# A change to a kernel

A Trainium2 kernel in raw Bass for eight cores. Each change is traced through the code before it is run; then its result is given, and at the end why.

## The inputs

From the reference program:

~~~python
D_MODEL = 1024
BATCH = 4
SEQ = 8192
DEPTH = 1
GLA_HEADS = 4
GLA_DV = D_MODEL // GLA_HEADS
GLA_DK = GLA_DV // 2
GLA_RANK = 16
GLA_TAU = 16.0
GLA_CHUNK = 64
SWA_HD = 64
SWA_HEADS = D_MODEL // SWA_HD
SWA_KV_HEADS = 2
SWA_WINDOW = 128
ROPE_DIM = SWA_HD // 4
ROPE_THETA = 500000.0
D_FF = 2816
CONV_W = 3
N_BRANCH = 2
LN_EPS = 1e-5
RMS_EPS = 1e-6
ALPHA = (2.0 * DEPTH) ** 0.25
BETA = (8.0 * DEPTH) ** -0.25
N_MOD = 6
SPLITS = (
    GLA_HEADS * GLA_DK,
    GLA_HEADS * GLA_DK,
    GLA_HEADS * GLA_DV,
    GLA_HEADS * GLA_DV,
    GLA_RANK,
    SWA_HEADS * SWA_HD,
    SWA_KV_HEADS * SWA_HD,
    SWA_KV_HEADS * SWA_HD,
    N_BRANCH * D_MODEL,
)
D_IN = sum(SPLITS)
SPLIT_POINTS = tuple(int(v) for v in np.cumsum(SPLITS)[:-1])
def setup_inputs(seed: int = 0) -> dict:
    key = jax.random.key(seed)
    ks = jax.random.split(key, 20)
    f32 = jnp.float32
    L, D = DEPTH, D_MODEL
    nrm = lambda k, shape, s: jax.random.normal(k, shape, f32) * s
    return {
        "x": nrm(ks[0], (BATCH, SEQ, D), 1.0),
        "c": nrm(ks[1], (BATCH, D), 1.0),
        "positions": jnp.broadcast_to(jnp.arange(SEQ, dtype=jnp.int32), (BATCH, SEQ)),
        "w_ada": nrm(ks[2], (L, D, N_MOD * D), 0.5 * D ** -0.5),
        "b_ada": nrm(ks[3], (L, N_MOD * D), 0.01),
        "w_in": nrm(ks[4], (L, D, D_IN), D ** -0.5),
        "gla_w_lr": nrm(ks[5], (L, GLA_RANK, GLA_HEADS * GLA_DK), GLA_RANK ** -0.5),
        "gla_b_lr": nrm(ks[6], (L, GLA_HEADS * GLA_DK), 0.01),
        "gla_norm_g": 1.0 + nrm(ks[7], (L, GLA_DV), 0.01),
        "swa_sinks": nrm(ks[8], (L, SWA_HEADS), 1.0),
        "w_o": nrm(ks[9], (L, D, D), BETA * D ** -0.5),
        "ln1_g": 1.0 + nrm(ks[10], (L, D), 0.01),
        "ln1_b": nrm(ks[11], (L, D), 0.01),
        "w_up": nrm(ks[12], (L, D, 2 * D_FF), D ** -0.5),
        "conv_w": nrm(ks[13], (L, CONV_W, 2 * D_FF), CONV_W ** -0.5),
        "conv_b": nrm(ks[14], (L, 2 * D_FF), 0.01),
        "w_down": nrm(ks[15], (L, D_FF, D), BETA * D_FF ** -0.5),
        "ln2_g": 1.0 + nrm(ks[16], (L, D), 0.01),
        "ln2_b": nrm(ks[17], (L, D), 0.01),
    }
~~~

## The kernel

This version passes the check below. Parts that the changes do not touch are left out, as marked.

~~~python
import numpy as np
from contextlib import ExitStack
import concourse.bass as bass
import concourse.mybir as mybir
from concourse.bass_utils import run_bass_kernel_spmd
F32 = mybir.dt.float32
BF16 = mybir.dt.bfloat16
I32 = mybir.dt.int32
AF = mybir.ActivationFunctionType
ALU = mybir.AluOpType
D = 1024
KC = 8
DFF = 2816
NUP = 44
# ... lines 15 to 22 left out
NPRE = 31
NSUB = 33
NTILE = 8
GROUPS = [list(range(i, min(i + 4, NPRE))) for i in range(0, NPRE, 4)]
NG = len(GROUPS)
# ... lines 28 to 30 left out
class Sig:
    def __init__(self, nc, st, name):
        self.sem = st.enter_context(nc.semaphore(name))
        self.n = 0
        self.value = {}
    def up(self, *event):
        self.n += 1
        self.value[event] = self.n
        return 1
    def landed(self, *event):
        self.n += 16
        self.value[event] = self.n
        return 16
    def of(self, *event):
        return self.value[event] if self.counted else 1
# ... lines 46 to 51 left out
class Region:
    def __init__(self, nc, start, end):
        self.nc, self.at, self.end = nc, start, end
    def put(self, name, shape, dt=F32):
        size = int(np.prod(shape[1:])) * (2 if dt == BF16 else 4)
        start = self.at
# ... lines 58 to 64 stand in the diff
        if g == NG:
# ... lines 66 to 91 stand in the diff
        runs = {"s": s, "t": s - 1, "w": s - 2, "n": s + 1}
        out += [(name, runs[run], a) for name, run, a in step if 0 <= runs[run] < NSUB]
    return out
PE_STEP = [("lra", "s", 0), ("kv", "s", 0), ("sc", "t", 0), ("wo", "w", 0), ("wo", "w", 1), ("sc", "t", 1), ("v", "s", 0), ("kqT", "t", 0), ("z", "s", 0),
# ... lines 96 to 98 left out
ACT_STEP = [("lra", "s", 0), ("kv", "s", 0), ("sc", "t", 0), ("v", "s", 0), ("sc", "t", 1), ("kqT", "t", 0), ("z", "s", 0), ("v", "s", 1), ("ln1", "w", 0),
            ("sc", "t", 2), ("qb", "s", 0), ("qb", "s", 1), ("D", "s", 0), ("sc", "t", 3), ("o", "t", 0), ("ln", "n", 0), ("r", "s", 0), ("r", "s", 1),
            ("swaT", "s", 0), ("ga", "s", 0), ("ga", "s", 1), ("xT", "n", 0), ("gb", "s", 0), ("gb", "s", 1), ("y", "t", 0)]
DVE_STEP = [("sc", "t", 0), ("kv", "s", 0), ("wo", "w", 0), ("wo", "w", 1), ("sc", "t", 1), ("ln1", "w", 0), ("A", "t", 0), ("z", "s", 0), ("U", "t", 0),
# ... lines 103 to 122 stand in the diff
def build():
    nc = bass.Bass("TRN2", target_bir_lowering=False)
    def din(name, shape, dt=F32):
        return nc.dram_tensor(name, list(shape), dt, kind="ExternalInput").ap()
    def dscr(name, shape, dt=BF16):
        return nc.dram_tensor(name, list(shape), dt, kind="Internal").ap()
# ... lines 129 to 140 left out
    ln_rows_d = din("ln_rows", [4, D])
# ... lines 142 to 154 left out
    with st:
        def sig(name):
            return Sig(nc, st, name)
# ... lines 158 to 164 left out
        w_o = wreg.put("w_o_sb", [128, KC, D], BF16)
# ... lines 166 to 168 left out
        c_start = ident_at - 11040
# ... lines 170 to 186 left out
        kT = creg.put("kT", [128, 2, 128], BF16)
# ... lines 188 to 191 left out
        mv = creg.put("mv", [128, 8, 2])
        rn = creg.put("rn", [128, 8, 3])
# ... lines 194 to 205 left out
        eps_ln, eps_rms, one_col, mhalf = small[:, 0:1], small[:, 1:2], small[:, 2:3], small[:, 3:4]
# ... lines 207 to 212 left out
        qtm = r2.put("qtm", [128, 16, 64], BF16)
# ... lines 214 to 218 left out
        ln_bc = r2.put("ln_bc", [128, 2, D])
        P = r2.put("P", [128, 16, 128], BF16)
        T = r2.put("T", [128, 4, 256], BF16)
# ... lines 222 to 228 left out
        kqT = r2.put("kqT", [128, 8, 128], BF16)
        sil = r2.put("sil", [128, D], BF16)
        RA = r2.put("RA", [128, D], BF16)
        SB = r2.put("SB", [128, D], BF16)
        qT = r2.put("qT", [128, 8, 128], BF16)
        U = r2.put("U", [128, 4, 256])
# ... lines 235 to 239 left out
        ktm = r2.put("ktm", [128, 128], BF16)
        ybf = Region(nc, p2_at, early_end).put("ybf", [128, D], BF16)
        yT = Region(nc, kqT_at, c_start).put("yT", [128, KC, 128], BF16)
        gate1 = Region(nc, gate1_at, c_start).put("gate1", [128, D])
        stage = [ya, tb]
# ... lines 245 to 253 left out
        hp_at = r1.at
# ... lines 255 to 257 left out
        G = r1.put("G", [128, 4, D])
        r1 = Region(nc, hTp_at, c_start)
# ... lines 260 to 267 stand in the diff
        posi = al.put("posi", [128, NSUB + 1], I32)
# ... lines 269 to 287 left out
        acc = [r3.put("acc%d" % i, [128, 512]) for i in range(5)]
# ... lines 289 to 293 left out
        edge = r3.put("edge", [128, NUP, 2])
# ... lines 295 to 300 left out
        w_col = {("k", 0): 272, ("q", 0): 784, ("v", 0): 1296, ("v", 1): 1808, ("qb", 0): 2320, ("qb", 1): 2832, ("r", 0): 3344, ("r", 1): 3856,
                 ("ga", 0): 4368, ("ga", 1): 4880, ("gb", 0): 5392, ("gb", 1): 5904}
# ... lines 303 to 311 stand in the diff
        ln3s = [k for k in norms3 if k[0] == "ln"]
# ... lines 313 to 319 left out
        aidx = {key: i for i, key in enumerate(acc_uses)}
        d_cst, d_cb, d_flag, d_ccol, d_wlr, d_gn, d_sink, d_pos, d_sc1, d_sh1, d_bcol, d_lnbc, d_gate1, d_wsm, d_c3, d_mod3, d_cast_up, d_cast_down = (
# ... lines 322 to 328 left out
        d_stage = [sig("d_stage%d" % i) for i in range(2)]
# ... lines 330 to 334 left out
        p_pre, p_mix, p_ffn = sig("p_pre"), sig("p_mix"), sig("p_ffn")
        a_silc, a_trig, a_xn, a_hTp, a_lraP, a_z, a_w, a_kTM, a_GT, a_U, a_hT, a_lra, a_v, a_kv, a_qtm, a_kqT, a_P, a_es, a_E, a_e, a_sq, \
            a_rms, a_qT, a_kT, a_sil, a_RA, a_SB, a_yT, a_h2T, a_halo, a_acc, a_gelu, a_norm = (
            sig("a_" + n) for n in ("silc", "trig", "xn", "hTp", "lraP", "z", "w", "kTM", "GT", "U", "hT", "lra", "v", "kv", "qtm", "kqT", "P",
                "es", "E", "e", "sq", "rms", "qT", "kT", "sil", "RA", "SB", "yT", "h2T", "halo", "acc", "gelu", "norm"))
        v_c, v_sc, v_ang, v_row, v_one, v_stat, v_hTp, v_ls, v_scan, v_tot, v_kout, v_s0, v_G, v_Gb, v_GT, v_hT, v_ropek, v_ropeq, v_cp, v_m, v_AT, v_U, \
# ... lines 341 to 348 stand in the diff
        sigs += list(d_w.values())
# ... lines 350 to 360 left out
        def sync_program(sy):
            def const(s, dst, src):
                sy.dma_start(out=dst, in_=src).then_inc(s.sem, s.landed())
            def load_x(m):
                src = x_main[m * 128:(m + 1) * 128, :] if m >= 0 else x_pre[(m + NPRE) * 128:(m + NPRE + 1) * 128, :]
                if m >= 4:
                    sy.wait_ge(d_xo[xslot(m - 4)].sem, d_xo[xslot(m - 4)].of(m - 4))
                elif m - 4 >= -NPRE:
                    sy.wait_ge(a_xn.sem, a_xn.of(m - 4))
                sy.dma_start(out=xr[xslot(m)][:, :], in_=src).then_inc(d_x[xslot(m)].sem, d_x[xslot(m)].landed(m))
            def load_rowb(i):
                v, hh = ADA[i]
                sy.dma_start(out=rowb[i % 2][:, :], in_=b_ada_d[:, v * D + hh * 512:v * D + hh * 512 + 512]).then_inc(
                    d_rowb[i % 2].sem, d_rowb[i % 2].landed(i))
            def row(i):
                v, hh = ADA[i]
                sy.wait_ge(v_row.sem, v_row.of(i))
                sy.dma_start(out=s_rows[v:v + 1, hh * 512:hh * 512 + 512], in_=rowb[i % 2][:, :]).then_inc(
                    d_rowo[i % 2].sem, d_rowo[i % 2].landed(i))
                if i + 2 < 12:
                    sy.wait_ge(d_rowo[i % 2].sem, d_rowo[i % 2].of(i))
                    load_rowb(i + 2)
# ... lines 383 to 405 left out
            sy.wait_ge(p_mix.sem, p_mix.of("kv", -1))
            for i in range(2):
                sy.wait_ge(d_rowo[i].sem, d_rowo[i].of(10 + i))
            const(d_sc1, sc1row[:, :], s_rows[1:2, :].partition_broadcast(128))
            const(d_sh1, sh1row[:, :], s_rows[0:1, :].partition_broadcast(128))
# ... lines 411 to 422 stand in the diff
            for s in range(NSUB + 2):
                if s == NSUB:
                    sy.wait_ge(d_cast_up.sem, d_cast_up.of(7))
                    for j in range(11):
                        key = up_key[j]
                        sy.wait_ge(p_mix.sem, p_mix.of(key[0], NSUB - 1, key[1]))
                        sy.dma_start(out=w_up[j][:, :, :], in_=s_up.rearrange("(k p) c -> p k c", p=128)[:, :, j * 512:(j + 1) * 512]).then_inc(
                            d_wup[j].sem, d_wup[j].landed())
# ... lines 431 to 437 left out
            def load_xa(i, s):
                k = lidx3[("ln", i, s)]
                if k >= 2:
                    sy.wait_ge(a_xn.sem, a_xn.of(*ln3s[k - 2][1:]))
                r0 = 128 + i * 512 + s * 128 if i >= 0 else 0
                sy.wait_ge(d_xo[xslot(r0 // 128)].sem, d_xo[xslot(r0 // 128)].of(r0 // 128))
                sy.dma_start(out=xas[k % 2][:, :], in_=s_x1[r0:r0 + 128, :]).then_inc(d_xa[k % 2].sem, d_xa[k % 2].landed(i, s))
            def load_xb(i, s):
                k = 4 * i + s
                if k >= 2:
                    u = k - 2
                    sy.wait_ge(d_out[k % 2].sem, d_out[k % 2].of(u // 4, u % 4))
                r0 = 128 + k * 128
                sy.dma_start(out=xbs[k % 2][:, :], in_=s_x1[r0:r0 + 128, :]).then_inc(d_xb[k % 2].sem, d_xb[k % 2].landed(i, s))
# ... lines 452 to 481 left out
        def tensor_program(te):
            rings = {"a": (0, 1, 2, 3), "k": (4, 5, 6, 7), "proj": (0, 1, 2), "att": (3, 4, 5, 6, 7), "up": (0, 1, 2, 3), "down": (4, 5), "xt": (6, 7)}
            turn, freed = {}, {}
            def take(ring, use, s, *event):
                i = turn.get(ring, 0)
                turn[ring] = i + 1
                b = rings[ring][i % len(rings[ring])]
                if b in freed:
                    s0, event0 = freed[b]
                    te.wait_ge(s0.sem, s0.of(*event0))
                freed[b] = (s, event)
                bank_of[use] = b
                return banks[b]
            def done(m, s, *event):
                m.then_inc(s.sem, s.up(*event))
            def row(i):
                bk = take("a", ("row", i), v_row, i)
                te.wait_ge(d_w[slab_key[i]].sem, d_w[slab_key[i]].of("ada", i))
                for kc in range(KC):
                    m = te.matmul(bk[0:1, :], lhsT=sc_bf[:, kc:kc + 1], rhs=w512[slab_key[i]][:, kc, :], start=(kc == 0), stop=(kc == KC - 1))
                done(m, p_pre, "row", i)
# ... lines 503 to 530 left out
            def pre_k(g, h):
# ... lines 532 to 538 left out
            def pre_kT(g, i):
                subs = range(2 * i, min(2 * i + 2, len(GROUPS[g])))
                bkb = take("a", ("pkT", g, i), a_kTM, g, i)[:, :].bitcast(BF16)
                te.wait_ge(v_kout.sem, v_kout.of(g, 3))
# ... lines 543 to 546 left out
            def pre_G(g, i):
                h, half = i // 2, i % 2
# ... lines 549 to 555 left out
            def kvlast(g, a):
                bk = take("a", ("kv", -1), v_ropek, -1)
                for kc in range(KC):
                    m = te.matmul(bk[:, 0:256], lhsT=hTp[:, kc, 256:384], rhs=w_sm[:, kc, 16:272], start=(kc == 0), stop=(kc == KC - 1))
                done(m, p_mix, "kv", -1)
            def GT_(g, h):
                bkb = take("a", ("GT", h), *((a_GT, h) if h % 2 == 0 else (v_GT, h)))[:, :].bitcast(BF16)
                te.wait_ge(v_Gb.sem, v_Gb.of(h))
                for kc in range(KC):
                    m = te.transpose(bkb[:, kc * 128:(kc + 1) * 128], Gb[:, h, kc * 128:(kc + 1) * 128], ident_bf[:, :])
                done(m, p_pre, "GT", h)
            def S_(g, h):
                bk = take("a", ("S", h), a_U, h)
                s0 = a_GT if h % 2 == 0 else v_GT
                te.wait_ge(s0.sem, s0.of(h))
                if h % 2 == 0:
                    te.wait_ge(d_w[("v", h // 2)].sem, d_w[("v", h // 2)].of())
# ... lines 573 to 576 left out
            def mod(g, a):
# ... lines 578 to 583 left out
                                          start=(kc == 0), stop=(kc == KC - 1))
# ... lines 585 to 604 stand in the diff
                    m = te.matmul(bk[:, 0:rhs.shape[2]], lhsT=hTs[s % 2][:, kc, :], rhs=rhs[:, kc, :], start=(kc == 0), stop=(kc == KC - 1))
                done(m, p_mix, *use)
            def have_w(s, key):
                if s == 0:
                    te.wait_ge(d_w[key].sem, d_w[key].of())
            def lra(s, a):
                bk = take("proj", ("lra", s), a_lra, s)
                te.wait_ge(a_hT.sem, a_hT.of(s))
                te.wait_ge(v_hT.sem, v_hT.of(s))
# ... lines 614 to 616 left out
            def kv(s, a):
                proj(("kv", s), s, w_sm[:, :, 16:272], v_ropek, s)
            def z(s, a):
                bk = take("proj", ("z", s), v_ls, s)
                te.wait_ge(a_lra.sem, a_lra.of(s))
                done(te.matmul(bk[:, :], lhsT=lraT[:, :], rhs=w_lr[:, :], start=True, stop=True), p_mix, "z", s)
            def v(s, j):
                proj(("v", s, j), s, w512[("v", j)], a_v, s, j)
            def qb(s, j):
                have_w(s, ("qb", j))
                proj(("qb", s, j), s, w512[("qb", j)], v_ropeq, s, j)
# ... lines 628 to 635 left out
            def ga(s, j):
                have_w(s, ("ga", j))
                proj(("ga", s, j), s, w512[("ga", j)], a_RA, s, j)
            def gb(s, j):
                have_w(s, ("gb", j))
                proj(("gb", s, j), s, w512[("gb", j)], a_SB, s, j)
            def D_(s, a):
# ... lines 643 to 649 left out
            def kqT_(t, a):
# ... lines 651 to 710 left out
            def swaT(s, a):
                if s >= 0:
                    bkb = take("att", ("qT", s), a_qT, s)[:, :].bitcast(BF16)
                    te.wait_ge(g_qtm.sem, g_qtm.of(s))
# ... lines 715 to 719 left out
                te.wait_ge(g_ktm.sem, g_ktm.of(s))
                done(te.transpose(bkb[:, 0:128], ktm[:, :], ident_bf[:, :]), p_mix, "kT", s)
            def y(t, a):
                bkb = take("att", ("y", t), a_yT, t)[:, :].bitcast(BF16)
                te.wait_ge(g_y.sem, g_y.of(t))
# ... lines 725 to 727 left out
            def wo(t, j):
                bk = take("att", ("wo", t, j), v_x, t, j)
                te.wait_ge(a_yT.sem, a_yT.of(t))
                if t == 0 and j == 0:
                    te.wait_ge(g_wo.sem, g_wo.of(KC - 1))
# ... lines 733 to 742 stand in the diff
                bkb = take("xt", ("xT3", i, s), *((a_h2T, i, s) if s % 2 == 0 else (v_h2T, i, s)))[:, :].bitcast(BF16)
# ... lines 744 to 757 left out
            def up(i, p):
                if p == 0:
                    te.wait_ge(a_h2T.sem, a_h2T.of(i, 2))
# ... lines 761 to 767 stand in the diff
                    done(m, p_ffn, "up", i, p, e)
            def down(i, g):
                s, half = g // 2, g % 2
                bk = take("down", ("down", i, g), v_dn, i, g, "psum")
                for kk in range(22):
                    if i == 0 and g == 0 and kk in (0, 8, 16):
                        te.wait_ge(d_wdn[kk // 8].sem, d_wdn[kk // 8].of())
                    if g == 0:
                        te.wait_ge(g_f.sem, g_f.of(i, kk))
                    m = te.matmul(bk[:, :], lhsT=fbuf[:, kk, s * 128:(s + 1) * 128], rhs=w_down[:, kk, half * 512:(half + 1) * 512],
                                  start=(kk == 0), stop=(kk == 21))
                done(m, p_ffn, "down", i, g)
            units = {"xT": xT3, "halo": halo_, "up": up, "down": down}
# ... lines 781 to 783 left out
        def scalar_program(ac):
# ... lines 785 to 787 left out
            def after(s, *event):
                ac.wait_ge(s.sem, s.of(*event))
            def act(out, in_, func, s, *event, **kw):
                ac.activation(out=out, in_=in_, func=func, **kw).then_inc(s.sem, s.up(*event))
# ... lines 792 to 837 left out
            def pre_k(g, h):
# ... lines 839 to 844 left out
            def pre_kT(g, i):
# ... lines 846 to 850 left out
            def GT_(g, h):
                bkb = full(p_pre, ("GT", h), "GT", h)[:, :].bitcast(BF16).rearrange("p (k f) -> p k f", k=KC)
                act(GT[:, h, :, :], bkb, AF.Copy, a_GT, h)
            def S_(g, h):
                bk = full(p_pre, ("S", h), "S", h)
                act(U[:, h, :], bk[:, 0:256], AF.Copy, a_U, h)
            def kv(s, a):
                bk = full(p_mix, ("kv", s), "kv", s)
                if s < 0:
                    after(g_init, "vb")
                else:
                    if s >= 2:
                        after(p_mix, "pv", s - 2, 1)
                    after(p_mix, "kT", s - 1)
# ... lines 865 to 881 stand in the diff
                if n == 0:
                    after(v_one, "col")
                if n >= 2:
                    after(p_mix, "gb", n - 2, 1)
                for kc in range(4):
                    act(hTs[n % 2][:, kc, :], bkb[:, kc * 128:(kc + 1) * 128], AF.Identity, a_hT, *((n,) if kc == 3 else (n, kc)),
                        scale=modcol[:, 1, kc:kc + 1], bias=modcol[:, 0, kc:kc + 1])
            def lra(s, a):
# ... lines 890 to 902 left out
            def v(s, j):
# ... lines 904 to 909 stand in the diff
                if t:
                    after(p_mix, "o", t - 1, 1)
                act(kqT[:, :, :], bkb, AF.Copy, a_kqT, t)
            def sc(t, u):
# ... lines 914 to 925 left out
            def qb(s, j):
# ... lines 927 to 930 left out
            def D_(s, a):
# ... lines 932 to 959 left out
            def ga(s, j):
# ... lines 961 to 964 left out
            def gb(s, j):
# ... lines 966 to 982 left out
            def ln1(t, a):
# ... lines 984 to 991 stand in the diff
                    units[name](s, a)
# ... lines 993 to 997 left out
            def ln3_(i, s):
# ... lines 999 to 1002 left out
            def xT3(i, s):
# ... lines 1004 to 1015 left out
            def acc_free(key):
# ... lines 1017 to 1022 left out
                        after(v_dn, u[1], u[2])
# ... lines 1024 to 1030 stand in the diff
                    c = 2 * p + e
                    bk = full(p_ffn, ("up", i, p, e), "up", i, p, e)
# ... lines 1033 to 1036 left out
                    act(halos[(i + 1) % 2][:, c, :], bk[:, 510:512], AF.Copy, a_halo, i, c)
                    a = acc_free(("up", i, p, e))
# ... lines 1039 to 1051 stand in the diff
        def vector_program(ve):
            def full(s, use, *event):
                ve.wait_ge(s.sem, s.of(*event))
                return banks[bank_of[use]]
            def after(s, *event):
                ve.wait_ge(s.sem, s.of(*event))
            def done(m, s, *event):
                m.then_inc(s.sem, s.up(*event))
# ... lines 1060 to 1066 left out
            def consts(g, a):
# ... lines 1068 to 1100 left out
            def row(i):
                after(d_rowb[i % 2], i)
                bk = full(p_pre, ("row", i), "row", i)
                done(ve.tensor_tensor(out=rowb[i % 2][:, :], in0=rowb[i % 2][:, :], in1=bk[0:1, :], op=ALU.add), v_row, i)
# ... lines 1105 to 1174 left out
            def Gb_(g, h):
# ... lines 1176 to 1184 left out
            def GT_(g, h):
# ... lines 1186 to 1194 left out
            def kv(s, a):
                bk = full(a_kv, ("kv", s), s)
                if s < 0:
                    after(a_trig, "cos")
                    after(p_pre, "kT", NG - 1, 1)
                if s >= 1:
                    after(g_qtm, s - 1)
# ... lines 1202 to 1215 stand in the diff
            def xT(n, a):
                bkb = full(p_mix, ("xT", n, 1), "xT", n, 1)[:, :].bitcast(BF16)
                if n >= 2:
                    after(p_mix, "gb", n - 2, 1)
                if n == 0:
                    after(v_one, "col")
                for c in range(4):
                    kc = 4 + c
                    done(ve.tensor_scalar(out=hTs[n % 2][:, kc, :], in0=bkb[:, c * 128:(c + 1) * 128], scalar1=modcol[:, 1, kc:kc + 1],
                                          scalar2=modcol[:, 0, kc:kc + 1], op0=ALU.mult, op1=ALU.add), v_hT, *((n,) if c == 3 else (n, c)))
# ... lines 1226 to 1229 left out
            def sc(t, u):
# ... lines 1231 to 1342 left out
            def ga(s, j):
# ... lines 1344 to 1347 left out
            def wo(t, j):
                bk = full(p_mix, ("wo", t, j), "wo", t, j)
                x = xr[xslot(t)][:, j * 512:(j + 1) * 512]
                done(ve.scalar_tensor_tensor(out=x, in0=x, scalar=float(ALPHA), in1=bk[:, :], op0=ALU.mult, op1=ALU.add), v_x, t, j)
# ... lines 1352 to 1358 stand in the diff
                    units[name](s, a)
            after(g_aff, NSUB - 1)
            def ln3_(i, s):
# ... lines 1362 to 1364 left out
            def xT3(i, s):
# ... lines 1366 to 1385 left out
            def edge_(i, a):
                if i == 0:
# ... lines 1388 to 1394 stand in the diff
                after(v_edge, i, 1)
# ... lines 1396 to 1399 left out
            def up(i, p):
                for e in range(2):
# ... lines 1402 to 1405 left out
                    done(ve.scalar_tensor_tensor(out=a[:, 1:512], in0=bk[:, 0:511], scalar=cw[:, 1, c:c + 1], in1=a[:, 1:512],
# ... lines 1407 to 1415 stand in the diff
                key = ("down", i, g)
# ... lines 1417 to 1424 left out
                done(ve.tensor_tensor(out=tmp[:, :], in0=bk[:, :], in1=gate2[:, half * 512:(half + 1) * 512], op=ALU.mult), v_dn, i, g, "psum")
# ... lines 1426 to 1432 left out
            units = {"ln": ln3_, "xT": xT3, "halo": halo_, "edge": edge_, "up": up, "down": down, "out": out}
# ... lines 1434 to 1436 left out
        def pool_program(po):
            def after(s, *event):
                po.wait_ge(s.sem, s.of(*event))
            def done(m, s, *event):
                m.then_inc(s.sem, s.up(*event))
            def cast(dst, c0, n, s):
                po.dma_start(out=dst[:, :, :], in_=w_in_d.rearrange("(k p) c -> p k c", p=128)[:, :, c0:c0 + n]).then_inc(s.sem, s.landed())
# ... lines 1444 to 1465 left out
            def rstd(key, mv_, rn_, eps, half, index, keys, last_use):
                par = index[key] % mv_.shape[1]
                after(v_stat, key)
                if last_use:
                    after(*last_use)
                done(po.tensor_tensor(out=rn_[:, par, 0:1], in0=mv_[:, par, 1:2], in1=eps, op=ALU.add), g_rstd, key, 0)
                after(g_rstd, key, 0)
                done(po.tensor_tensor(out=rn_[:, par, 1:2], in0=rn_[:, par, 0:1], in1=half, op=ALU.pow), g_rstd, key, 1)
                after(g_rstd, key, 1)
                done(po.tensor_scalar(out=rn_[:, par, 2:3], in0=mv_[:, par, 0:1], scalar1=rn_[:, par, 1:2], scalar2=-1.0, op0=ALU.mult, op1=ALU.mult),
                     g_rstd, key)
            def used(key):
                i = nidx[key] - 8
                if i < 0:
                    return None
                u = norms[i]
                return {"p": (a_xn, u[1] - NPRE), "ln": (a_xn, u[1]), "ln1": (a_norm, u[1])}[u[0]]
# ... lines 1483 to 1512 left out
            for name, g, a in POOL_RUN:
                if name == "ln":
                    pre_ln(g, a)
                elif name == "casts":
# ... lines 1517 to 1526 stand in the diff
                rope_k(s)
            def qb(s, j):
# ... lines 1529 to 1534 left out
            def T_(s, a):
# ... lines 1536 to 1547 left out
            def ga(s, j):
# ... lines 1549 to 1558 left out
            def ln1(t, a):
# ... lines 1560 to 1562 left out
                if t == 0:
                    after(d_lnbc, 1)
# ... lines 1565 to 1571 stand in the diff
                if name in units:
                    units[name](s, a)
                if name == "ln1" and s < len(casts):
                    dst, src, sg = casts[s]
                    po.dma_start(out=dst, in_=src).then_inc(sg.sem, sg.landed(s if s < 8 else s - 8))
            po.memset(small3[:, 0:1], LN_EPS)
            done(po.memset(small3[:, 1:2], -0.5), g_init3)
# ... lines 1579 to 1591 stand in the diff
                after(a_norm, i, s)
# ... lines 1593 to 1599 stand in the diff
        programs = (tensor_program, scalar_program, vector_program, pool_program, sync_program)
# ... lines 1601 to 1627 left out
    qa, ka, va, ra, lra, qb, kb, vb, gates = np.split(w_in, sp, axis=1)
    qb = np.concatenate([np.concatenate([qb[:, 64 * h:64 * h + 64], qb[:, 64 * (h + 8):64 * (h + 8) + 64]], axis=1) for h in range(8)], axis=1)
    w_all = np.ascontiguousarray(np.concatenate([lra, kb, vb, ka, qa, va, qb, ra, gates], axis=1))
    order = np.concatenate([np.concatenate([np.arange(128 * p, 128 * p + 128), DFF + np.arange(128 * p, 128 * p + 128)]) for p in range(22)])
# ... lines 1632 to 1653 left out
        first = max(start - 128, 0)
# ... lines 1655 to 1663 left out
def kernel(x, c, positions, w_ada, b_ada, w_in, gla_w_lr, gla_b_lr, gla_norm_g, swa_sinks,
           w_o, ln1_g, ln1_b, w_up, conv_w, conv_b, w_down, ln2_g, ln2_b):
    B, S, _ = x.shape
    half = S // 2
# ... lines 1668 to 1677 left out
~~~

## The check

Each version is built for the chip and then run in the instruction-level simulator with its race detector on. The run must end, and the outputs must be finite and agree with the reference within bounds. A version can fail by a data race, a semaphore race, a deadlock, NaN or inf, wrong values, a read of memory that it has not written, or a refusal by the build. The simulator fills memory that was never written with NaN and refuses most reads of bytes that still belong to an earlier tile. The race detector takes semaphore waits and drains, with what follows from them, as order. Queue order serves between TensorE's matmuls and transposes, except in the row-tile case below; on another engine it does not order a compute instruction's write after an earlier compute instruction's read, whatever the distance. It also counts as data races, when nothing orders them, two engines on one PSUM bank and 32-partition quadrant, reads included; two matmuls from different row tiles of one tiling mode into one bank and quadrant; and two Pool instructions in which different Q7 cores both read or both write the same 16 partitions, the cores being counted from each operand's start partition. A wait on an engine's compute instruction covers its earlier compute instructions. Most reads of SBUF or PSUM bytes last written under another tensor's name are refused, padding included.

## Change 1, to the kernel above

~~~diff
--- before.py
+++ after.py
@@ -58,7 +58,7 @@
         self.at = (start + size + 31) // 32 * 32
         assert self.at <= self.end, (name, self.at, self.end)
         return self.nc.alloc_sbuf_tensor_at(name, list(shape), dt, offset=start)
-def pre_steps(first, step, last=()):
+def pre_steps(first, step):
     out = list(first)
     for g in range(NG + 1):
         groups = {"g": g, "b": g - 1, "n": g + 1}
@@ -66,26 +66,23 @@
             out.append(("kvlast", 0, 0))
         for name, group, a in step:
             k = groups[group]
-            if 0 <= k < NG and not (name == "ln" and a >= len(GROUPS[k])):
+            if 0 <= k < NG and not (name == "ln" and a >= len(GROUPS[k])) and not (name in ("ln0", "xT0") and k < NG - 1):
                 out.append((name, k, a))
         out += [("row", 0, i) for i in ROWS.get(g, ())]
-    return out + list(last)
+    return out
 PE_FIRST = [("mod", 0, 0)] + [("xT", 0, i) for i in range(4)]
 PE_PRE = [("lra", "g", 0), ("k", "g", 0), ("z", "g", 0), ("z", "g", 1), ("kT", "b", 0), ("kT", "b", 1), ("k", "g", 1), ("z", "g", 2), ("z", "g", 3),
           ("G", "b", 0), ("G", "b", 1), ("k", "g", 2), ("G", "b", 2), ("G", "b", 3), ("k", "g", 3), ("G", "b", 4), ("G", "b", 5),
-          ("xT", "n", 0), ("xT", "n", 1), ("xT", "n", 2), ("xT", "n", 3), ("G", "b", 6), ("G", "b", 7)]
-PE_LAST = [("GT", 0, 0), ("GT", 0, 1), ("S", 0, 0), ("GT", 0, 2), ("S", 0, 1), ("GT", 0, 3), ("S", 0, 2), ("S", 0, 3)]
+          ("xT", "n", 0), ("xT", "n", 1), ("xT", "n", 2), ("xT", "n", 3), ("xT0", "b", 0), ("G", "b", 6), ("G", "b", 7)]
 ACT_FIRST = [("ln", 0, 0), ("ln", 0, 1), ("ln", 0, 2), ("ln", 0, 3), ("trig", 0, 0), ("xT", 0, 0), ("xT", 0, 2)]
-ACT_PRE = [("lra", "g", 0), ("z", "g", 0), ("z", "g", 1), ("kT", "b", 0), ("kT", "b", 1), ("w", "g", 0), ("z", "g", 2), ("w", "g", 1), ("ln", "n", 0),
+ACT_PRE = [("lra", "g", 0), ("z", "g", 0), ("z", "g", 1), ("kT", "b", 0), ("kT", "b", 1), ("ln0", "b", 0), ("w", "g", 0), ("z", "g", 2), ("w", "g", 1), ("ln", "n", 0),
            ("z", "g", 3), ("w", "g", 2), ("ln", "n", 1), ("ln", "n", 2), ("w", "g", 3), ("ln", "n", 3), ("xT", "n", 0), ("xT", "n", 2)]
-ACT_LAST = [("GT", 0, 0), ("GT", 0, 2), ("S", 0, 0), ("S", 0, 1), ("S", 0, 2), ("S", 0, 3)]
 DVE_FIRST = [("ln", 0, 0), ("ln", 0, 1), ("ln", 0, 2), ("ln", 0, 3), ("consts", 0, 0), ("mod", 0, 0), ("xT", 0, 1), ("xT", 0, 3)]
-DVE_PRE = [("ln", "n", 0), ("ln", "n", 1), ("z", "g", 0), ("z", "g", 1), ("w", "g", 0), ("G", "b", 0), ("z", "g", 2), ("G", "b", 1), ("w", "g", 1),
+DVE_PRE = [("ln0", "b", 0), ("ln", "n", 0), ("ln", "n", 1), ("z", "g", 0), ("z", "g", 1), ("w", "g", 0), ("G", "b", 0), ("z", "g", 2), ("G", "b", 1), ("w", "g", 1),
            ("ln", "n", 2), ("G", "b", 2), ("z", "g", 3), ("G", "b", 3), ("w", "g", 2), ("ln", "n", 3), ("G", "b", 4), ("w", "g", 3), ("G", "b", 5),
            ("xT", "n", 1), ("xT", "n", 3), ("G", "b", 6), ("G", "b", 7)]
-DVE_LAST = [("Gb", 0, 0), ("Gb", 0, 1), ("Gb", 0, 2), ("GT", 0, 1), ("Gb", 0, 3), ("GT", 0, 3)]
 POOL_FIRST = [("ln", 0, 0), ("ln", 0, 1), ("ln", 0, 2), ("ln", 0, 3)]
-POOL_PRE = [("ln", "n", 0), ("ln", "n", 1), ("ln", "n", 2), ("ln", "n", 3), ("casts", "g", 0)]
+POOL_PRE = [("ln0", "b", 0), ("ln", "n", 0), ("ln", "n", 1), ("ln", "n", 2), ("ln", "n", 3), ("casts", "g", 0)]
 def mix_steps(step):
     out = []
     for s in range(NSUB + 2):
@@ -103,20 +100,40 @@
             ("sc", "t", 2), ("qb", "s", 0), ("qb", "s", 1), ("D", "s", 0), ("pt", "t", 0), ("ln", "n", 0), ("sc", "t", 3), ("q", "s", 0), ("o", "t", 0),
             ("k", "s", 0), ("pv", "t", 0), ("pt", "t", 1), ("pv", "t", 1), ("ga", "s", 1), ("xT", "n", 0)]
 POOL_STEP = [("kv", "s", 0), ("ln1", "w", 0), ("qb", "s", 1), ("ln", "n", 0), ("D", "s", 0), ("y", "t", 0), ("ga", "s", 1)]
+PE_JOIN = {("v", 0, 0): [("GT", 0, 0)], ("v", 0, 1): [("GT", 0, 1)], ("qb", 0, 0): [("S", 0, 0), ("GT", 0, 2)], ("qb", 0, 1): [("S", 0, 1), ("GT", 0, 3)],
+           ("D", 0, 0): [("S", 0, 2)], ("q", 0, 0): [("S", 0, 3)]}
+ACT_JOIN = {("z", 0, 0): [("GT", 0, 0)], ("v", 0, 1): [("S", 0, 0)], ("qb", 0, 0): [("GT", 0, 2), ("S", 0, 1)], ("qb", 0, 1): [("S", 0, 2)],
+            ("D", 0, 0): [("S", 0, 3)]}
+DVE_JOIN = {("xT", 0, 0): [("Gb", 0, 0), ("Gb", 0, 1)], ("kv", 0, 0): [("Gb", 0, 2)], ("z", 0, 0): [("GT", 0, 1), ("Gb", 0, 3)],
+            ("qb", 0, 0): [("GT", 0, 3)]}
+POOL_JOIN = {("kv", 0, 0): [("wo", 0, 0), ("wo", 0, 1)], ("qb", 0, 1): [("wo", 0, 2)], ("ln", 1, 0): [("wo", 0, 3)],
+             ("D", 0, 0): [("wo", 0, kc) for kc in range(4, 8)]}
+def joined(order, places):
+    out = []
+    for unit in order:
+        out.append(unit)
+        out += places.get(unit, ())
+    return out
 def ffn_order():
     out = [("ln", -1, 0), ("xT", -1, 0)]
     for s in range(4):
         out += [("ln", 0, s)] + ([("halo", 0, 0)] if s == 3 else []) + [("xT", 0, s)]
     for i in range(NTILE):
         out += [("edge", i, 0)]
-        out += [("up", i, p) for p in range(22)]
         more = i + 1 < NTILE
+        for p in range(22):
+            out += [("up", i, p)]
+            if more and p in (15, 18):
+                out += [("ln", i + 1, p // 18)]
+        out += [("last", i, 21)]
+        if more:
+            out += [("xT", i + 1, 0), ("xT", i + 1, 1)]
         for g in range(8):
             out += [("down", i, g)]
-            if more and g < 4:
-                out += [("ln", i + 1, g)]
-            if more and 2 <= g < 6:
-                out += [("xT", i + 1, g - 2)]
+            if more and g in (0, 2):
+                out += [("ln", i + 1, 2 + g // 2)]
+            if more and g in (3, 5):
+                out += [("xT", i + 1, 2 + g // 4)]
             if g % 2:
                 out += [("out", i, g // 2)]
     return out
@@ -260,8 +277,8 @@
         sc1row = r1.put("sc1row", [128, D])
         sh1row = r1.put("sh1row", [128, D])
         free = [i for i in range(3) if i != (NG - 1) % 3]
-        Gb = Region(nc, hp_at + free[0] * 8192, c_start).put("Gb", [128, 4, D], BF16)
-        GT = Region(nc, hp_at + free[1] * 8192, c_start).put("GT", [128, 4, KC, 128], BF16)
+        Gb = Region(nc, hp_at + free[1] * 8192, c_start).put("Gb", [128, 4, D], BF16)
+        GT = Region(nc, hp_at + free[0] * 8192, c_start).put("GT", [128, 4, KC, 128], BF16)
         al = Region(nc, p2_at, early_end)
         cbt = al.put("cbt", [128, 384])
         al.at = p2_at + 2048
@@ -303,9 +320,10 @@
         up_key = [("v", 0), ("v", 1), ("qb", 0), ("qb", 1), ("q", 0), ("k", 0), ("r", 0), ("r", 1), ("ga", 0), ("ga", 1), ("gb", 0)]
         FFN = ffn_order()
         PE_RUN, ACT_RUN, DVE_RUN, POOL_RUN = (pre_steps(*orders) for orders in (
-            (PE_FIRST, PE_PRE, PE_LAST), (ACT_FIRST, ACT_PRE, ACT_LAST), (DVE_FIRST, DVE_PRE, DVE_LAST), (POOL_FIRST, POOL_PRE)))
-        PE_MIX, ACT_MIX, DVE_MIX, POOL_MIX = ([("ln", 0, 0), ("xT", 0, 0)] + mix_steps(step) for step in (PE_STEP, ACT_STEP, DVE_STEP, POOL_STEP))
-        norms = [("p",) + (g * 4 + s,) for name, g, s in DVE_RUN if name == "ln"] + [(name, i) for name, i, a in DVE_MIX if name in ("ln", "ln1")]
+            (PE_FIRST, PE_PRE), (ACT_FIRST, ACT_PRE), (DVE_FIRST, DVE_PRE), (POOL_FIRST, POOL_PRE)))
+        PE_MIX, ACT_MIX, DVE_MIX, POOL_MIX = (joined([("xT", 0, 0)] + mix_steps(step), places) for step, places in (
+            (PE_STEP, PE_JOIN), (ACT_STEP, ACT_JOIN), (DVE_STEP, DVE_JOIN), (POOL_STEP, POOL_JOIN)))
+        norms = [("p",) + (g * 4 + s,) for name, g, s in DVE_RUN if name == "ln"] + [("ln", 0)] + [(name, i) for name, i, a in DVE_MIX if name in ("ln", "ln1")]
         nidx = {key: i for i, key in enumerate(norms)}
         norms3 = [(name, i, a) for name, i, a in FFN if name in ("ln", "out")]
         nidx3 = {key: i for i, key in enumerate(norms3)}
@@ -341,8 +359,8 @@
             v_ein, v_qm, v_km, v_PT, v_den, v_tb, v_tb2, v_ya, v_RA, v_x, v_h2T, v_halo, v_edge, v_acc, v_dn = (
             sig("v_" + n) for n in ("c", "sc", "ang", "row", "one", "stat", "hTp", "ls", "scan", "tot", "kout", "s0", "G", "Gb", "GT", "hT", "ropek", "ropeq",
                 "cp", "m", "AT", "U", "ein", "qm", "km", "PT", "den", "tb", "tb2", "ya", "RA", "x", "h2T", "halo", "edge", "acc", "dn"))
-        g_init, g_rstd, g_wo, g_ktm, g_qtm, g_T, g_RA, g_y, g_aff, g_init3, g_f, g_out = (
-            sig("g_" + n) for n in ("init", "rstd", "wo", "ktm", "qtm", "T", "RA", "y", "aff", "init3", "f", "out"))
+        g_init, g_rstd, g_wo, g_ktm, g_qtm, g_T, g_RA, g_y, g_aff, g_init3, g_edge, g_f, g_out = (
+            sig("g_" + n) for n in ("init", "rstd", "wo", "ktm", "qtm", "T", "RA", "y", "aff", "init3", "edge", "f", "out"))
         sigs = [v for v in locals().values() if isinstance(v, Sig)]
         for group in (d_rowb, d_rowo, d_x, d_xo, d_stage, d_wup, d_wdn, d_xa, d_xb, d_out):
             sigs += group
@@ -411,12 +429,13 @@
             sy.wait_ge(p_pre.sem, p_pre.of("GT", 3))
             sy.wait_ge(v_Gb.sem, v_Gb.of(3))
             const(d_gate1, gate1[:, :], s_rows[2:3, :].partition_broadcast(128))
-            for i in range(2):
-                sy.dma_start(out=ln_bc[:, i, :], in_=ln_rows_d[i:i + 1, :].partition_broadcast(128)).then_inc(d_lnbc.sem, d_lnbc.landed(i))
             for kc in range(KC):
                 if kc >= 2:
                     sy.wait_ge(g_wo.sem, g_wo.of(kc - 2))
                 sy.dma_start(out=stage[kc % 2][:, :], in_=w_o_d[kc * 128:(kc + 1) * 128, :]).then_inc(d_stage[kc % 2].sem, d_stage[kc % 2].landed(kc))
+            sy.wait_ge(p_pre.sem, p_pre.of("S", 3))
+            for i in range(2):
+                sy.dma_start(out=ln_bc[:, i, :], in_=ln_rows_d[i:i + 1, :].partition_broadcast(128)).then_inc(d_lnbc.sem, d_lnbc.landed(i))
             def store_x1(t):
                 sy.wait_ge(g_aff.sem, g_aff.of(t))
                 sy.dma_start(out=s_x1[t * 128:(t + 1) * 128, :], in_=xr[xslot(t)][:, :]).then_inc(d_xo[xslot(t)].sem, d_xo[xslot(t)].landed(t))
@@ -585,20 +604,16 @@
                 done(m, p_pre, "mod")
             te.wait_ge(v_sc.sem, v_sc.of())
             te.wait_ge(v_c.sem, v_c.of())
-            units = {"mod": mod, "xT": pre_xT, "lra": pre_lra, "z": pre_z, "k": pre_k, "kT": pre_kT, "G": pre_G, "kvlast": kvlast, "GT": GT_, "S": S_}
-            for name, g, a in PE_RUN:
-                if name == "row":
-                    row(a)
-                elif name in units:
-                    units[name](g, a)
             def xT(n, a):
                 te.wait_ge(a_xn.sem, a_xn.of(n))
                 for half in range(2):
-                    bkb = take("proj", ("xT", n, half), *((a_hT, n) if half == 0 else (v_hT, n)))[:, :].bitcast(BF16)
+                    bkb = take("proj" if n else "att", ("xT", n, half), *((a_hT, n) if half == 0 else (v_hT, n)))[:, :].bitcast(BF16)
                     for c in range(4):
                         kc = half * 4 + c
                         m = te.transpose(bkb[:, c * 128:(c + 1) * 128], xn[:, kc * 128:(kc + 1) * 128], ident_bf[:, :])
                     done(m, p_mix, "xT", n, half)
+            def xT0(g, a):
+                xT(0, 0)
             def proj(use, s, rhs, s0, *event):
                 bk = take("proj", use, s0, *event)
                 for kc in range(KC):
@@ -733,10 +748,16 @@
                 for kc in range(KC):
                     m = te.matmul(bk[:, :], lhsT=yT[:, kc, :], rhs=w_o[:, kc, j * 512:(j + 1) * 512], start=(kc == 0), stop=(kc == KC - 1))
                 done(m, p_mix, "wo", t, j)
+            run_units = {"mod": mod, "xT": pre_xT, "lra": pre_lra, "z": pre_z, "k": pre_k, "kT": pre_kT, "G": pre_G, "kvlast": kvlast, "xT0": xT0}
+            for name, g, a in PE_RUN:
+                if name == "row":
+                    row(a)
+                elif name in run_units:
+                    run_units[name](g, a)
             swaT(-1, 0)
-            units = {"xT": xT, "lra": lra, "kv": kv, "z": z, "v": v, "qb": qb, "q": q, "k": k, "r": r, "ga": ga, "gb": gb, "D": D_, "kqT": kqT_, "A": A_,
+            units = {"GT": GT_, "S": S_, "xT": xT, "lra": lra, "kv": kv, "z": z, "v": v, "qb": qb, "q": q, "k": k, "r": r, "ga": ga, "gb": gb, "D": D_, "kqT": kqT_, "A": A_,
                      "U": U_, "o": o_, "sc": sc, "pt": pt, "pv": pv, "swaT": swaT, "y": y, "wo": wo}
-            for name, s, a in PE_MIX:
+            for name, s, a in PE_MIX[1:]:
                 if name in units:
                     units[name](s, a)
             def xT3(i, s):
@@ -761,7 +782,7 @@
                     te.wait_ge(v_h2T.sem, v_h2T.of(i, 3))
                 for e in range(2):
                     c = 2 * p + e
-                    bk = take("up", ("up", i, p, e), v_acc, i, p, e, "psum")
+                    bk = take("up", ("up", i, p, e), v_acc, i, p, e)
                     for kc in range(KC):
                         m = te.matmul(bk[:, :], lhsT=w_up[c // 4][:, kc, (c % 4) * 128:(c % 4 + 1) * 128], rhs=h2T[:, kc, :],
                                       start=(kc == 0), stop=(kc == KC - 1))
@@ -865,17 +886,15 @@
                 act(vb[:, vslot(s), :, 0:64], bk[:, 128:256].rearrange("p (g d) -> p g d", g=2), AF.Copy, a_kv, s, "v")
                 act(ktm[:, :].rearrange("p (g d) -> p g d", g=2)[:, :, 16:64], bk[:, 0:128].rearrange("p (g d) -> p g d", g=2)[:, :, 16:64],
                     AF.Copy, a_kv, s)
-            units = {"ln": pre_ln, "trig": trig, "xT": pre_xT, "lra": pre_lra, "z": pre_z, "w": pre_k, "kT": pre_kT, "GT": GT_, "S": S_}
-            for name, g, a in ACT_RUN:
-                if name == "kvlast":
-                    kv(-1, 0)
-                elif name in units:
-                    units[name](g, a)
+            def ln0(g, a):
+                ln(0, 0)
             def ln(n, a):
                 par = nidx[("ln", n)] % 8
                 after(g_rstd, ("ln", n))
                 if n:
                     after(p_mix, "xT", n - 1, 1)
+                else:
+                    after(v_kout, NG - 1, 3)
                 act(xn[:, :], xr[xslot(n)][:, :], AF.Identity, a_xn, n, scale=rn[:, par, 1:2], bias=rn[:, par, 2:3])
             def xT(n, a):
                 bkb = full(p_mix, ("xT", n, 0), "xT", n, 0)[:, :].bitcast(BF16)
@@ -904,6 +923,8 @@
                 bk = full(p_mix, ("v", s, j), "v", s, j)
                 if s >= 2 and j == 0:
                     after(p_mix, "o", s - 2, 1)
+                elif s == 0 and j == 0:
+                    after(p_pre, "GT", 0)
                 act(va[s % 2][:, j * 512:(j + 1) * 512], bk[:, :], AF.Copy, a_v, s, j)
             def kqT_(t, a):
                 bkb = full(p_mix, ("kqT", t), "kqT", t)[:, :].bitcast(BF16).rearrange("p (i t) -> p i t", i=8)
@@ -984,8 +1005,14 @@
                 par = nidx[("ln1", t)] % 8
                 after(g_rstd, ("ln1", t))
                 act(xr[xslot(t)][:, :], xr[xslot(t)][:, :], AF.Identity, a_norm, t, scale=rn[:, par, 1:2], bias=rn[:, par, 2:3])
+            run_units = {"ln": pre_ln, "trig": trig, "xT": pre_xT, "lra": pre_lra, "z": pre_z, "w": pre_k, "kT": pre_kT, "ln0": ln0}
+            for name, g, a in ACT_RUN:
+                if name == "kvlast":
+                    kv(-1, 0)
+                elif name in run_units:
+                    run_units[name](g, a)
             swaT(-1, 0)
-            units = {"ln": ln, "xT": xT, "lra": lra, "kv": kv, "z": z, "v": v, "kqT": kqT_, "sc": sc, "qb": qb, "D": D_, "o": o_, "r": r, "ga": ga, "gb": gb,
+            units = {"GT": GT_, "S": S_, "ln": ln, "xT": xT, "lra": lra, "kv": kv, "z": z, "v": v, "kqT": kqT_, "sc": sc, "qb": qb, "D": D_, "o": o_, "r": r, "ga": ga, "gb": gb,
                      "swaT": swaT, "y": y, "ln1": ln1}
             for name, s, a in ACT_MIX:
                 if name in units:
@@ -1024,7 +1051,7 @@
                 return acc[k % len(acc)]
             def gelu(i, p):
                 a = acc[aidx[("up", i, p, 0)] % len(acc)]
-                after(v_acc, i, p, 0)
+                after(g_edge, i, p, 0)
                 act(a[:, :], a[:, :], AF.Gelu, a_gelu, i, p)
             def up(i, p):
                 for e in range(2):
@@ -1039,13 +1066,10 @@
                     act(a[:, :], bk[:, :], AF.Identity, a_acc, i, p, e, scale=cw[:, 2, c:c + 1], bias=cb[:, c:c + 1])
                 if p:
                     gelu(i, p - 1)
-            def down(i, g):
-                if g == 0:
-                    gelu(i, 21)
             def out(i, s):
                 x = xbs[(4 * i + s) % 2]
                 norm3(("out", i, s), x[:, :], x[:, :], a_norm, i, s)
-            units = {"ln": ln3_, "xT": xT3, "up": up, "down": down, "out": out}
+            units = {"ln": ln3_, "xT": xT3, "up": up, "last": gelu, "out": out}
             for name, i, a in FFN:
                 if name in units:
                     units[name](i, a)
@@ -1202,14 +1226,8 @@
                 elif s == 0:
                     after(g_ktm, -1)
                 done(rotate(bk[:, 0:128], 2, 0, s, "k"), v_ropek, s)
-            units = {"ln": pre_ln, "consts": consts, "mod": mod, "xT": pre_xT, "z": pre_z, "w": pre_k, "G": pre_G, "Gb": Gb_, "GT": GT_}
-            for name, g, a in DVE_RUN:
-                if name == "row":
-                    row(a)
-                elif name == "kvlast":
-                    kv(-1, 0)
-                elif name in units:
-                    units[name](g, a)
+            def ln0(g, a):
+                ln(0, 0)
             def ln(n, a):
                 after(d_x[xslot(n)], n)
                 norm(("ln", n), xr[xslot(n)], stats, mv, nidx, norms)
@@ -1352,7 +1370,15 @@
             def ln1(t, a):
                 after(v_x, t, 1)
                 norm(("ln1", t), xr[xslot(t)], stats, mv, nidx, norms)
-            units = {"ln": ln, "xT": xT, "kv": kv, "z": z, "sc": sc, "A": A_, "U": U_, "qb": qb, "D": D_, "q": q, "k": k, "o": o_, "pt": pt, "pv": pv,
+            run_units = {"ln": pre_ln, "consts": consts, "mod": mod, "xT": pre_xT, "z": pre_z, "w": pre_k, "G": pre_G, "ln0": ln0}
+            for name, g, a in DVE_RUN:
+                if name == "row":
+                    row(a)
+                elif name == "kvlast":
+                    kv(-1, 0)
+                elif name in run_units:
+                    run_units[name](g, a)
+            units = {"Gb": Gb_, "GT": GT_, "ln": ln, "xT": xT, "kv": kv, "z": z, "sc": sc, "A": A_, "U": U_, "qb": qb, "D": D_, "q": q, "k": k, "o": o_, "pt": pt, "pv": pv,
                      "ga": ga, "wo": wo, "ln1": ln1}
             for name, s, a in DVE_MIX:
                 if name in units:
@@ -1388,7 +1414,7 @@
                     after(v_halo)
                 else:
                     after(a_halo, i - 1, NUP - 1)
-                    after(v_acc, i - 1, 21, 1)
+                    after(g_edge, i - 1, 21, 1)
                 h = halos[i % 2]
                 done(ve.tensor_tensor(out=edge[:, :, 0], in0=h[:, :, 0], in1=cw[:, 0, :], op=ALU.mult), v_edge, i, 0)
                 done(ve.tensor_tensor(out=edge[:, :, 1], in0=h[:, :, 1], in1=cw[:, 1, :], op=ALU.mult), v_edge, i, 1)
@@ -1407,9 +1433,7 @@
                                                  op0=ALU.mult, op1=ALU.add), v_acc, i, p, e, 1)
                     after(v_acc, i, p, e, 1)
                     done(ve.scalar_tensor_tensor(out=a[:, 2:512], in0=bk[:, 0:510], scalar=cw[:, 0, c:c + 1], in1=a[:, 2:512],
-                                                 op0=ALU.mult, op1=ALU.add), v_acc, i, p, e, "psum")
-                    after(v_acc, i, p, e, "psum")
-                    done(ve.tensor_tensor(out=a[:, 0:2], in0=a[:, 0:2], in1=edge[:, c, :], op=ALU.add), v_acc, i, p, e)
+                                                 op0=ALU.mult, op1=ALU.add), v_acc, i, p, e)
             def down(i, g):
                 s, half = g // 2, g % 2
                 x = xbs[(4 * i + s) % 2][:, half * 512:(half + 1) * 512]
@@ -1517,10 +1541,8 @@
                     casts_in(g, a)
                 elif name == "kvlast":
                     rope_k(-1)
-            after(d_gate1)
-            for kc in range(KC):
-                after(d_stage[kc % 2], kc)
-                done(po.tensor_tensor(out=w_o[:, kc, :], in0=stage[kc % 2][:, :], in1=gate1[:, :], op=ALU.mult), g_wo, kc)
+                elif name == "ln0":
+                    rstd(("ln", 0), mv, rn, eps_ln, mhalf, nidx, norms, used(("ln", 0)))
             def ln(n, a):
                 rstd(("ln", n), mv, rn, eps_ln, mhalf, nidx, norms, used(("ln", n)))
             def kv(s, a):
@@ -1565,7 +1587,12 @@
                 done(po.tensor_tensor(out=x[:, :], in0=x[:, :], in1=ln_bc[:, 0, :], op=ALU.mult), g_aff, t, "g")
                 after(g_aff, t, "g")
                 done(po.tensor_tensor(out=x[:, :], in0=x[:, :], in1=ln_bc[:, 1, :], op=ALU.add), g_aff, t)
-            units = {"ln": ln, "kv": kv, "qb": qb, "D": T_, "ga": ga, "y": y, "ln1": ln1}
+            def wo(zero, kc):
+                if kc == 0:
+                    after(d_gate1)
+                after(d_stage[kc % 2], kc)
+                done(po.tensor_tensor(out=w_o[:, kc, :], in0=stage[kc % 2][:, :], in1=gate1[:, :], op=ALU.mult), g_wo, kc)
+            units = {"wo": wo, "ln": ln, "kv": kv, "qb": qb, "D": T_, "ga": ga, "y": y, "ln1": ln1}
             casts = [(s_up[i * 128:(i + 1) * 128, :], w_up_d[i * 128:(i + 1) * 128, :], d_cast_up) for i in range(8)]
             casts += [(s_down[i * 256:(i + 1) * 256, :], w_down_d[i * 256:(i + 1) * 256, :], d_cast_down) for i in range(11)]
             for name, s, a in POOL_MIX:
@@ -1579,13 +1606,22 @@
             after(g_init3)
             def ln3_(i, s):
                 rstd(("ln", i, s), mv3, rn3, small3[:, 0:1], small3[:, 1:2], nidx3, norms3, used3(("ln", i, s)))
-            def up(i, p):
+            def product(i, p):
                 ag, av = (acc[aidx[("up", i, p, e)] % len(acc)] for e in range(2))
                 if p == 0 and i:
                     after(p_ffn, "down", i - 1, 7)
                 after(a_gelu, i, p)
-                after(v_acc, i, p, 1)
+                after(g_edge, i, p, 1)
                 done(po.tensor_tensor(out=fbuf[:, p, :], in0=ag[:, :], in1=av[:, :], op=ALU.mult), g_f, i, p)
+            def up(i, p):
+                if p == 0:
+                    after(v_edge, i)
+                for e in range(2):
+                    a = acc[aidx[("up", i, p, e)] % len(acc)]
+                    after(v_acc, i, p, e)
+                    done(po.tensor_tensor(out=a[:, 0:2], in0=a[:, 0:2], in1=edge[:, 2 * p + e, :], op=ALU.add), g_edge, i, p, e)
+                    if p and e == 0:
+                        product(i, p - 1)
             def out(i, s):
                 rstd(("out", i, s), mv3, rn3, small3[:, 0:1], small3[:, 1:2], nidx3, norms3, used3(("out", i, s)))
                 x = xbs[(4 * i + s) % 2]
@@ -1593,7 +1629,7 @@
                 done(po.tensor_tensor(out=x[:, :], in0=x[:, :], in1=ln3[:, 0, :], op=ALU.mult), g_out, i, s, "g")
                 after(g_out, i, s, "g")
                 done(po.tensor_tensor(out=x[:, :], in0=x[:, :], in1=ln3[:, 1, :], op=ALU.add), g_out, i, s)
-            units = {"ln": ln3_, "up": up, "out": out}
+            units = {"ln": ln3_, "up": up, "last": product, "out": out}
             for name, i, a in FFN:
                 if name in units:
                     units[name](i, a)
~~~

### Trace

**Step 1. Hunks in order.**
- `pre_steps` loses `last`; `ln0`, `xT0` appear only for k = NG-1. The `*_LAST` lists go.
- `PE_JOIN` to `POOL_JOIN` thread `Gb`, `GT`, `S`, `wo` through the mixing steps.
- `ffn_order`: next-tile norms move to p = 15, 18 and g = 0, 2; transposes move to after `last` and to g = 3, 5; new unit `last`.
- `Gb` and `GT` swap regions. `norms` gets ("ln", 0) after the prefix norms.
- New semaphore `g_edge`.
- Sync: `ln_bc` load moves behind p_pre ("S", 3).
- PE: xT(0) uses ring `att`; run loop moved down; bank freed by v_acc (i, p, e).
- ACT: `ln0`, waits on v_kout and ("GT", 0); gelu waits g_edge.
- DVE: `ln0`; edge add dropped. Pool: rstd for ln 0, `wo` units, edge add, delayed `product`.

**Step 2. Prefix run.** GROUPS cover 31 subs in 4s, so NG = 8. At g = 8 only "b" (k = 7) is in range, and `k < NG - 1` is false, so each `ln0`/`xT0` is emitted once. `kvlast` is first there on every engine. Pool's rope_k(-1) and DVE's kv(-1) both precede ln0, the same order on both.
Chain: DVE ln(0) needs d_x of 0; Pool rstd needs v_stat; ACT ln(0) needs g_rstd and v_kout (7, 3), which DVE made at g = 7; PE xT0 needs a_xn(0). No cycle among these. The sync lines that load x(0) are left out.
`PE_MIX[1:]`, with ("xT",0,0) at the front, keeps xT(0) from being issued twice. ACT and DVE still evacuate it from the first mix entry. DVE's copy comes after its own G 6 and 7. Parity: `nidx[("ln",0)]` = 31, slot 7; `used` gives norms[23], a "p" key, hence a_xn(23-31). Consistent in both programs.

**Step 3. PSUM rings in step 0.** For s = 0, t and w units drop out. The proj ring is first used here: lra bank 0, kv bank 1, v(0,0) bank 2, z bank 0. Printed PE order is lra, kv, v(0,0), then joined GT(0), ..., z.
Question: can GT(0) land badly? ACT order is lra, kv, v(0,0), z, GT(0). ACT v(0,0) has `after(p_pre, "GT", 0)`. If GT(0) took bank 2, it would wait a_v(0,0): a cycle. If bank 0, z would wait a_GT(0), which ACT issues behind z: another. Banks 1 and 3 are free of this.
The index is the number of earlier "a" takes mod 4. The printed move of xT(0) to `att` starts proj at bank 0; with proj for xT(0), v(0,0) would have been on bank 1 and z on 2. No printed line closes this count.

**Step 4. The rest of the join, with GT(0) on bank 1 as the trial.** It waits v_ropek(0); DVE order is xT(0), Gb0, Gb1, kv(0), Gb2, z, GT1, Gb3, so Gb0 and kv both come earlier. If v(0,1) is the next proj take, it gets bank 1 and waits a_GT(0), which ACT issues before v(0,1). GT(1) on bank 2 waits a_v(0,0): met. S(0) needs a_GT(0), on bank 3. GT(2) needs v_Gb(2), before DVE z. ACT then runs S0, qb00, GT2, S1, qb01, S2, D, S3; PE has S1 behind its qb(0,1), so ACT's S1 before its qb01 asks only for PE's next unit, with v_GT(1) done. GT(3) needs Gb3 and is drained by DVE after qb00.

**Step 5. Pool and sync.** Pool: kv(0), wo0, wo1, qb(0,1), wo2, ln(1), wo3, D(0), wo4 to wo7, ga. wo0 waits d_gate1, which waits p_pre GT 3. Sync stage loads: kc = 2 waits g_wo(0), kc = 7 waits g_wo(5); Pool takes two, one, one, then four, with two stages, so no starvation. `ln_bc` comes behind S 3, and Pool's ln1(0), which reads it after d_lnbc, is in step 2. PE wo(0,0) still waits g_wo(7).

**Step 6. Overlays.** free = [0, 2], so Gb sits at hp_at + 16384 and GT at hp_at, 8192 bytes each. Both are written by their own names before reading: v_Gb before the transposes, a_GT/v_GT before S. The new va wait covers va[0] against Gb reads. ln_bc is kept behind the last S read. What else of r2 lies over them is left out, as is the order of DVE's first ya/tb write after Pool's stage read; g_RA(0), if that write waits for it, follows wo7 on Pool.
Does U written by S(0) meet Gb's later reads differently?

**Step 7. Feed-forward edge add.** DVE writes a[:, 1:512], waits, writes a[:, 2:512] with v_acc (i, p, e). Pool waits that, then adds edge into a[:, 0:2], all SBUF, legal for Pool. ACT gelu waits g_edge (i,p,0); product waits a_gelu and g_edge (i,p,1). The two Pool accesses are semaphore-ordered. edge is rewritten after g_edge (i-1, 21, 1), the last Pool read; Pool waits v_edge(i) at p = 0. The PSUM bank is released at the final DVE read.
Five accs, p = 10: use 20 replaces (7,1), use 21 replaces (8,0). Pool's product(8) runs within up(9), needing gelu(8), issued by ACT at the end of up(9). All precede ACT up(10). At p = 21, `last` issues gelu(21) and product(21) before the down units. No cycle.

**Step 8. Moved norms.** p // 18 gives ln 0 and 1; g = 0, 2 give ln 2, 3; xT 2, 3 at g = 3, 5. Every ln precedes its xT, with at most two outstanding, agreeing with two `xas`. Whether the normalised buffer has two slots is left out. h2T: ACT's evacuation waits for PE transposes behind up(i, 21), and a wait covers the earlier PE instructions. ln 2 now precedes out(i, 0), so sync must load it without waiting on that store; those sync lines are left out.

**Step 9. Weighing.** No printed line fails. Next are the unseen overlays, then the sync order for ln 2. The forecast is a pass, with deadlock the main alternative.

Verdict before the run: it passes the check (chance of passing: 68 in 100).

### Result

The version failed with a data race.

~~~text
RaceCondition: Single-core race (core 0)
READ(w_v0_43) without proper synchronization with prior op WRITE(w_v0_43) that updates d_w_v0 to 32, but this READ only waited on d_w_v0 >= 16. The prior op is SDMA packets on SWDGE queue 0 (qPoolDynamic) engines 0,1,2,3,4,5,6,7,8,9,10,11,12,13,14,15 (#22 on engine 0).
Prior Instruction I-32199 :  PL DMACopy out=[dt.bfloat16@w_v0_43_set:[[4096, 128], [512, 8], [1, 512]]] in=[dt.float32@w_in_set+1296:[[6416, 128], [821248, 8], [1, 512]]] queue=qPoolDynamic mode=Copy oob_is_err=True cce_op=AluOpType.bypass single_packet=False ant_dge_precooked=False  update:S[d_w_v0]+=16
Current Instruction I-1762 :  PE Matmult out=[dt.float32@bank2_set:[[512, 128], [1, 512]]] in=[dt.bfloat16@w_v0_43_set:[[4096, 128], [1, 512]], dt.bfloat16@hT0_93_set:[[1024, 128], [1, 128]]] start_tensor_calc=True stop_tensor_calc=False tile_size=(128, 128) tile_position=(0, 0) 
~~~

## Trying a fix

The prior op is Pool's DMA from w_in column 1296, ("v", 0), which raises d_w_v0 to 32. The current PE matmul writes bank2: proj's v(0,0), with hTs[0] as lhsT. PE had waited only to 16, the slab's ada load in row(i). `v(s, j)` has no have_w; before the change, `S_` waited for d_w[("v", h // 2)] at h = 0 and 2, ahead of all mixing. PE_JOIN now puts S(0) behind qb(0,0) and S(2) behind D(0), after v(0,0) and v(0,1). Each v(0,j) must wait for its weight load, so `have_w(s, ("v", j))` mends both halves, as in qb, ga and gb. Moving S earlier would undo the interleaving. S_ may keep its waits.

~~~diff
--- before.py
+++ after.py
@@ -637,4 +637,5 @@
                 done(te.matmul(bk[:, :], lhsT=lraT[:, :], rhs=w_lr[:, :], start=True, stop=True), p_mix, "z", s)
             def v(s, j):
+                have_w(s, ("v", j))
                 proj(("v", s, j), s, w512[("v", j)], a_v, s, j)
             def qb(s, j):
~~~

PE now waits for the full weight count before either v slab is read, and later subs follow by queue order. The loads belong to Pool's prefix casts, ahead of its mixing units, so the wait should close no cycle, and no space or bank changes. What could still fail is hidden behind the first race: the bank phase of GT(0), or an overlay of gate1, stage or Gb whose bounds are not printed. A pass is the likelier outcome. Chance of passing: 74 in 100.

The patched version deadlocked.

~~~text
DeadlockException: Deadlock detected!
simulate(): machine quiescent with 5 timeline(s) still parked — deadlock:
  Core 0: ACT waits for PE, PE waits for ACT.
  Core 0: ACT is stuck at I-18199 (EventSemaphore, just before kernel.py:813): p_pre (Sem164) is 197 and must be >= 198. PE I-1780 (Matmult, kernel.py:584) would add 1, but comes 9 instructions after I-1771, where PE is stuck; 7 more instructions would add to it.
  Core 0: PE is stuck at I-1771 (EventSemaphore, just before kernel.py:584): a_v (Sem179) is 0 and must be >= 1. ACT I-18200 (Activation, kernel.py:813) would add 1, but comes 1 instruction after I-18199, where ACT is stuck; 65 more instructions would add to it.
[cut]
~~~

### A second try, on top of the first

The first fault is gone; a deadlock that it hid now shows. PE I-1771 needs a_v 1, v(0,0)'s evacuation; I-1780, nine later, is GT(0)'s eighth transpose after its bank wait and v_Gb wait. ACT I-18199 needs p_pre 198, GT(0), before that evacuation, I-18200. So `take("a", ("GT", 0), ...)` got bank 2, held by v(0,0): step 3's first cycle. PE_JOIN, placing GT(0) after v(0,0), set it off. ACT's wait must stay, likely because va[0] covers Gb's first rows. GT(0) must therefore precede v(0,0) on PE. Bank 2 then passes to v(0,0) on a_GT(0), so ACT's copy must precede its v(0,0) too. Both join after kv(0); DVE issues Gb(0) before its kv(0).

~~~diff
--- before.py
+++ after.py
@@ -101,7 +101,7 @@
             ("k", "s", 0), ("pv", "t", 0), ("pt", "t", 1), ("pv", "t", 1), ("ga", "s", 1), ("xT", "n", 0)]
 POOL_STEP = [("kv", "s", 0), ("ln1", "w", 0), ("qb", "s", 1), ("ln", "n", 0), ("D", "s", 0), ("y", "t", 0), ("ga", "s", 1)]
-PE_JOIN = {("v", 0, 0): [("GT", 0, 0)], ("v", 0, 1): [("GT", 0, 1)], ("qb", 0, 0): [("S", 0, 0), ("GT", 0, 2)], ("qb", 0, 1): [("S", 0, 1), ("GT", 0, 3)],
+PE_JOIN = {("kv", 0, 0): [("GT", 0, 0)], ("v", 0, 1): [("GT", 0, 1)], ("qb", 0, 0): [("S", 0, 0), ("GT", 0, 2)], ("qb", 0, 1): [("S", 0, 1), ("GT", 0, 3)],
            ("D", 0, 0): [("S", 0, 2)], ("q", 0, 0): [("S", 0, 3)]}
-ACT_JOIN = {("z", 0, 0): [("GT", 0, 0)], ("v", 0, 1): [("S", 0, 0)], ("qb", 0, 0): [("GT", 0, 2), ("S", 0, 1)], ("qb", 0, 1): [("S", 0, 2)],
+ACT_JOIN = {("kv", 0, 0): [("GT", 0, 0)], ("v", 0, 1): [("S", 0, 0)], ("qb", 0, 0): [("GT", 0, 2), ("S", 0, 1)], ("qb", 0, 1): [("S", 0, 2)],
             ("D", 0, 0): [("S", 0, 3)]}
 DVE_JOIN = {("xT", 0, 0): [("Gb", 0, 0), ("Gb", 0, 1)], ("kv", 0, 0): [("Gb", 0, 2)], ("z", 0, 0): [("GT", 0, 1), ("Gb", 0, 3)],
~~~

GT(0) now waits only for bank 2's prefix user and v_Gb(0), and both engines issue it before v(0,0). The later takes follow: GT(1) bank 3, S(0) 0, GT(2) 1, S(1) 2, GT(3) 3, S(2) 0, S(3) 1. With the printed ACT and DVE orders the releases known so far come in time. The left-out rest of PE_STEP, D's ring and the overlays of gate1 and stage remain the risks, and they weigh noticeably against a likely pass. Chance of passing: 66 in 100.

The patched version passed the check.

The run confirms that both faults are gone on the simulator (the patched version was not run on a chip), but not the "likely" overlay of va[0] and Gb, a guess at left-out lines. The patch cures both. "GT(0) must therefore precede v(0,0)" is false: another ring, such as the printed `"k": (4, 5, 6, 7)`, could also break the cycle. What it gives up is GT(0)'s place behind `v(0, 0)` on PE and behind `z` on ACT.

## Why change 1 failed

It comes from the message. The Trainium skill's page on DMA agrees: only the full increment says that the data has landed. Before the change, `PE_LAST` protected `v` by queue order behind `S_`.

A chip is exposed too: the matmul could multiply by leftover ada weights or a half-landed slab, with no error. How often is not run.

The second fault has another rule: a PSUM bank is taken in PE's order and freed in the evacuating engine's order, so a unit must not need a bank whose release waits for that same unit. Before the change, `ACT_LAST` copied GT(0) before any `v` unit took a bank, and ACT's `v` had no wait for it.

The trace in hindsight. Step 4 followed S(0) only for banks and `a_GT(0)`. It did not ask what else `S_` waits for, or which units had relied on that wait. The printed `S_` carries the `d_w[("v", h // 2)]` wait, and printed `v` goes straight to `proj` while `qb`, `ga` and `gb` each call `have_w`. Listing the moved unit's waits would have shown it.

Step 4 also put GT(0) on bank 1 as a trial, and what it found holds for that trial alone. Step 3 had the cycle right for bank 2, and its bank for `v(0, 0)` agrees with the first message. The second run settles the phase that step 3 left open: it was bank 2.

Step 9's "No printed line fails" is therefore false. It did name deadlock as the main alternative, but took the unseen overlays for the next risk, where PE's weight read was at fault. Step 6's claim that the wait "covers va[0] against Gb reads" rests on a layout that is not printed. The patched version keeps that wait, so its pass does not show the claim true or false.

To carry over. When a unit is moved later on its engine, list every wait inside it and check that each unit that relied on one of them is still ordered after the same count, above all where one semaphore counts successive loads into one buffer. Where the unit also takes a bank from a shared ring, work out which bank it gets and check that bank's release for a cycle; where the ring's phase cannot be worked out, check every possible phase.
